# A change to a kernel

A Trainium2 kernel in raw Bass. Each change is traced through the code before it is run; then its result is given, and at the end why.

## The inputs

From the reference program:

~~~python
D_MODEL = 1024
BATCH = 1
SEQ = 128
DEPTH = 2
DEC_BATCH = 1
DEC_SEQ = 1024
PAST_LEN = 128
GRID_W = 64
HEAD_DIM = 64
D_POOL = D_MODEL // 4
D_ATTN = D_MODEL // 2
D_DELTA = D_MODEL // 4
D_MIX = D_POOL + D_ATTN + D_DELTA
POOL_WINDOWS = (2, 4, 8, 16)
N_POOL_GROUPS = 4
POOL_GROUP_DIM = D_POOL // N_POOL_GROUPS
N_Q_HEADS = D_ATTN // HEAD_DIM
N_KV_HEADS = 2
Q_PER_KV = N_Q_HEADS // N_KV_HEADS
D_KV = N_KV_HEADS * HEAD_DIM
N_DELTA_HEADS = D_DELTA // HEAD_DIM
CONV_K = 4
CHUNK = 64
Q_BLOCK = 128
ROPE_THETA = 10000.0
EPS = 1e-6
IN_WIDTHS = (D_POOL, D_POOL, D_ATTN, D_KV, D_KV, D_ATTN, 3 * D_DELTA, 2 * N_DELTA_HEADS, 2 * N_DELTA_HEADS, D_DELTA)
D_IN = sum(IN_WIDTHS)
kernel_name = "hybrid_pool_gqa_deltanet_diffusion_step"
~~~

The reference program's inputs, by name, type and shape:

~~~text
x_prompt: float32 [1, 128, 1024]
x_sample: float32 [1, 1024, 1024]
cache_attn_k: float32 [1, 2, 128, 2, 64]
cache_attn_v: float32 [1, 2, 128, 2, 64]
state_delta: float32 [1, 2, 2, 4, 64, 64]
c: float32 [1, 1024]
c_ctx: float32 [1024]
w_mod: float32 [2, 1024, 3072]
b_mod: float32 [2, 3072]
norm_pre: float32 [2, 1024]
norm_post: float32 [2, 1024]
w_in: float32 [2, 1024, 2832]
w_out: float32 [2, 1024, 1024]
pool_w: float32 [2, 4, 64, 64]
pool_scale: float32 [2, 256]
q_norm: float32 [2, 64]
k_norm: float32 [2, 64]
conv_w: float32 [2, 4, 768]
a_log: float32 [2, 2, 4]
dt_bias: float32 [2, 2, 4]
o_norm: float32 [2, 64]
~~~

## The kernel

This version passes the check below. Parts that the changes do not touch are left out, as marked.

~~~python
from contextlib import ExitStack
import math
import concourse.bass as bass
from concourse import mybir
F32 = mybir.dt.float32
F32R = mybir.dt.float32r
ALU = mybir.AluOpType
ACT = mybir.ActivationFunctionType
AX_X = mybir.AxisListType.X
AX_XY = mybir.AxisListType.XY
P = 128
DEPTH = 2
D = 1024
KD = D // P
N_LAT, N_CTX = 1024, 128
T = N_LAT + N_CTX
NT = T // P
CTX = NT - 1
GRP = 384
# ... lines 20 to 28 left out
CHUNKS = [(O_DELTA, WC, "delta"), (O_DELTA + WC, WC, "delta"), (O_DELTA + 2 * WC, WC, "delta"),
# ... lines 30 to 38 left out
N_MASK = 6
LEVELS = 6
CHUNK = 64
# ... lines 42 to 47 left out
class Sems:
    def __init__(self, nc, ctx, stage):
        self.nc, self.ctx, self.stage, self.all = nc, ctx, stage, []
    def __call__(self, name):
        s = self.ctx.enter_context(self.nc.semaphore(f"{self.stage}_{name}"))
        self.all.append(s)
        return s
def clear(nc, sems):
    with nc.Block() as block:
        @block.sync
        def _(sp):
            numbers = sorted(s.num for s in sems.all)
            first = numbers[0]
            for n, after in zip(numbers, numbers[1:] + [None]):
                if after != n + 1:
                    sp.sem_clear(range(first, n + 1))
                    first = after
# ... lines 65 to 70 left out
        last = nc.tensor.matmul(out, a_lo(i), b_hi(i), start=False, stop=(i == n - 1))
    return last
def load_x(nc, io, eng, l, t, dst, done):
    src = io["x_prompt"][0] if t == CTX else io["x_sample"][0, t * P:t * P + P, :]
# ... lines 75 to 82 stand in the diff
COLUMN_TURNS = {9: 4, 15: 6, 20: 8, 25: 10}
BORDER = 2368
W0_HOLE = 1536
def enter_memory(nc, m, l):
    with ExitStack() as ctx:
        def sb(name, shape, dt=F32):
            return ctx.enter_context(nc.sbuf_tensor(f"in_{name}_{l}", shape, dt))
        def both(name, shape):
            with nc.sbuf_tensor(f"in_{name}_{l}", shape, F32) as raw:
# ... lines 92 to 95 left out
            v["h_hi"] = sb("h_hi", [P, KD, T], F32R)
# ... lines 97 to 118 left out
            v["h_hi"] = sb("h_hi", [P, KD, T], F32R)
# ... lines 120 to 127 left out
def enter(nc, io, m, l, ctx, v, before=None):
    sem = Sems(nc, ctx, f"in{l}")
# ... lines 130 to 141 left out
    if l == 0:
        x = zf[:, 0:X_RING * D].rearrange("p (i d) -> p i d", d=D)
        xn = zf[:, X_RING * D:(X_RING + 2) * D].rearrange("p (i d) -> p i d", d=D)
        csil = zf[:, (X_RING + 2) * D:(X_RING + 2) * D + 32 * KD].rearrange("p (k c) -> p k c", c=32)
        cond = zf[:, (X_RING + 2) * D + 32 * KD:(X_RING + 2) * D + 34 * KD].rearrange("p (k c) -> p k c", c=2)
        wm = [zzf[:, 4 * D * i:4 * D * i + 4 * D].rearrange("p (k c) -> p k c", c=512) for i in range(2)]
        wg = zf[:, 0:4 * D].rearrange("p (k c) -> p k c", c=512)
        scratch = v["scratch"]
        sq = scratch[:, 0:D]
        mrow = [scratch[:, D + 512 * n:D + 512 * n + 512] for n in range(4)]
        mrow += 2 * [zf[:, X_RING * D + 512 * n:X_RING * D + 512 * n + 512] for n in range(4)]
        ss, rsq, mod = v["ss"], v["rsq"], v["mod"]
    else:
# ... lines 155 to 160 stand in the diff
    summed, root, scaled, x_turned, x_copied = (sem(n) for n in ("summed", "root", "scaled", "x_turned", "x_copied"))
    modulated, h_high, h_done, columns_read = (sem(n) for n in ("modulated", "h_high", "h_done", "columns_read"))
    w_in = [sem(f"w_in{i}") for i in range(2)]
    w1_high = sem("w1_high")
    g_out = [sem(f"g_out{i}") for i in range(3)]
    padded, lo_done, product, emptied = sem("padded"), sem("lo_done"), sem("product"), sem("emptied")
# ... lines 167 to 172 left out
    ps, h_hi, z, zc, zu = m["ps"], v["h_hi"], m["z"], m["zc"], m["zu"]
    w_dram = layer(io["w_in"], l).rearrange("(k p) n -> p k n", p=P)
    w_mod = [layer(io["w_mod"], i).rearrange("(k p) n -> p k n", p=P) for i in range(DEPTH)]
# ... lines 176 to 185 left out
    def h_low(k, tk):
        return in_h("h_lo", k, tk)
    def ring(n):
        return (n + 4 * l) % NB
    def w_parts(i):
        if l and i == 0:
            return v["first_w"], m["first_hi"], v["first_w_lo"]
        return wst[:, i % 2], w_hi[:, i % 2], w_lo[:, i % 2]
# ... lines 194 to 201 left out
    def units(kind, cols, first=False):
# ... lines 203 to 207 left out
    def products_before(i):
        return sum(len(units(kind, cols)) for _, cols, kind in CHUNKS[:i])
    first_of = {kind: products_before([k for _, _, k in CHUNKS].index(kind)) for kind in ("pool", "tokens")}
# ... lines 211 to 214 left out
    def loads_of(i):
        c0, cols, _ = CHUNKS[i]
        return [(0, c0, WC), (WC, O_BA, NBA)] if cols > WC else [(0, c0, cols)]
# ... lines 218 to 223 stand in the diff
        if l == 0:
            act.wait_ge(x_in[t % X_RING], 16 * (t // X_RING + 1))
            act.drain()
# ... lines 227 to 233 left out
    def x_root(pool, t):
        pool.wait_ge(summed, t + 1)
        nc.gpsimd.tensor_scalar(rsq[:, t:t + 1], ss[:, t:t + 1], 1.0 / D, EPS, ALU.mult, ALU.add)
        pool.drain()
        nc.gpsimd.tensor_tensor(rsq[:, t:t + 1], rsq[:, t:t + 1], m["mhalf"][:, 0:1], ALU.pow).then_inc(root, 1)
# ... lines 239 to 253 left out
    def x_copy(act, t):
        act.wait_ge(x_turned, t + 1)
        tk = slice(P * t, P * t + P)
        nc.scalar.activation(h_raw(slice(0, KD), tk), x_banks(t), ACT.Copy).then_inc(x_copied, 1)
    def modulate(dve, g, k):
        if l:
            dve.wait_ge(x_copied, 3 * g + 3)
        for tk, c in h_parts(g):
            last = nc.vector.tensor_scalar(h_raw(k, tk), h_raw(k, tk), m["scale"][:, l, k, c:c + 1],
                                           m["shift"][:, l, k, c:c + 1], ALU.mult, ALU.add)
        last.then_inc(modulated, 1)
# ... lines 265 to 272 left out
    def first_split(dve):
        raw, hi, lo = w_parts(0)
        dve.wait_ge(w_in[0], 16)
        nc.vector.tensor_copy(hi[:], raw[:])
        dve.drain()
        nc.vector.tensor_tensor(lo[:], raw[:], hi[:].bitcast(F32), ALU.subtract).then_inc(lo_done, 1)
    def sync(sp):
        def weights(i):
            if i >= 2 + l:
                sp.wait_ge(product, products_before(i - 1))
            elif l:
                before["all_multiplied"](sp)
            for at, c0, cols in loads_of(i):
                sp.dma_start(wst[:, i % 2, :, at:at + cols], w_dram[:, :, c0:c0 + cols]).then_inc(w_in[i % 2], 16)
        def gate_weights(n):
            part, half = divmod(n % 6, 2) if n >= 6 else (2, n - 4)
            if n >= 5:
                sp.wait_ge(mod_mm, n)
            c0 = D * part + 512 * half
            sp.dma_start(wg, w_mod[n // 6][:, :, c0:c0 + 512]).then_inc(wg_in, 16)
        stored = 0
        def gates(i):
            nonlocal stored
            c0, cols, kind = CHUNKS[i]
            for j, (b, g) in enumerate(units(kind, cols)):
                sp.wait_ge(emptied, products_before(i) + j + 1)
                sp.dma_start(io["gates"][GATE_BLOCK[c0] + b, :, GRP * g:GRP * g + GRP],
                             gate[:, stored % 3, :]).then_inc(g_out[stored % 3], 16)
# ... lines 301 to 307 stand in the diff
                    if i >= X_RING:
# ... lines 309 to 319 stand in the diff
            weights(2)
            gate_weights(6)
            gate_weights(7)
# ... lines 323 to 352 left out
        for i in range(3):
            sp.wait_ge(g_out[i], 16 * (stored // 3))
        sp.wait_ge(rows_out, 32)
# ... lines 356 to 364 stand in the diff
            pool.wait_ge(mod_mm, 4)
        else:
            before["all_added"](pool)
# ... lines 368 to 373 left out
        def windows(b):
# ... lines 375 to 377 left out
            pool.drain()
            half = top if b == 0 else slice(0, P)
            nc.gpsimd.tensor_tensor(wb[half, 0:UW - 3], wa[half, 0:UW - 3], wa[half, 2:UW - 1], ALU.add)
            pool.drain()
            if b == 1:
                nc.gpsimd.tensor_tensor(wa[:, 0:UW - 7], wb[:, 0:UW - 7], wb[:, 4:UW - 3], ALU.add)
                pool.drain()
                nc.gpsimd.tensor_tensor(wb[top, 0:UW - 15], wa[top, 0:UW - 15], wa[top, 8:UW - 7], ALU.add)
                pool.drain()
# ... lines 387 to 397 left out
            pool.drain()
            for s, i, u in parts():
                nc.gpsimd.tensor_tensor(u, s, u, ALU.subtract)
            pool.drain()
# ... lines 402 to 410 left out
        pool.drain()
        nc.gpsimd.tensor_tensor(ssd[:], ssd[:], m["mhalf"][:, 0:72].rearrange("p (t h) -> p t h", h=8), ALU.pow)
        pool.drain()
        nc.gpsimd.tensor_scalar(ssd[:, :, 0:4], ssd[:, :, 0:4], HD ** -0.5, None, ALU.mult)
        pool.drain()
# ... lines 416 to 428 left out
        pool.drain()
        nc.gpsimd.tensor_tensor(ssa[:], ssa[:], m["mhalf"][:, 0:90].rearrange("p (t h) -> p t h", h=10),
                                ALU.pow).then_inc(root_a, 1)
    def vector(dve, last_half=None):
        def split(i):
            raw, hi, lo = (w[:, :, 0:CHUNKS[i][1]] for w in w_parts(i))
            if l and i == 1:
                dve.wait_ge(w1_high, 1)
            else:
                dve.wait_ge(w_in[i % 2], landed(i))
                nc.vector.tensor_copy(hi, raw)
                dve.drain()
            nc.vector.tensor_tensor(lo, raw, hi.bitcast(F32), ALU.subtract).then_inc(lo_done, 1)
        def convolve(b):
# ... lines 443 to 446 left out
            for j in range(1, 4):
                dve.drain()
# ... lines 449 to 452 left out
        def decays():
# ... lines 454 to 458 left out
            dve.drain()
            nc.vector.tensor_scalar(na, sx, -1.0, None, ALU.mult)
            dve.drain()
# ... lines 462 to 464 left out
            dve.drain()
# ... lines 466 to 472 left out
            dve.drain()
            nc.vector.scalar_tensor_tensor(out=rest, in0=sp_[:, 0], scalar=-1.0, in1=m["gc"][:],
                                           op0=ALU.mult, op1=ALU.subtract)
            dve.drain()
# ... lines 477 to 481 left out
            dve.drain()
# ... lines 483 to 487 left out
        def rotary(t):
# ... lines 489 to 496 left out
            dve.drain()
# ... lines 498 to 503 left out
            for h0, h1, i in parts:
                nc.vector.tensor_tensor(q[:, h0:h1], ra[:, h0:h1],
                                        tab[:, i].unsqueeze(1).broadcast_to([P, h1 - h0, HD]), ALU.mult)
                for e in range(2):
                    nc.vector.tensor_tensor(
                        rb[:, h0:h1].rearrange("p h (d two) -> p h d two", two=2)[:, :, :, e],
                        ra[:, h0:h1].rearrange("p h (d two) -> p h d two", two=2)[:, :, :, 1 - e],
                        tab[:, 2 + i].rearrange("p (d two) -> p d two", two=2)[:, :, e].unsqueeze(1)
                        .broadcast_to([P, h1 - h0, HD // 2]), ALU.mult)
# ... lines 513 to 526 stand in the diff
            part, i = (2, 0) if n == 4 else (n // 2 - 3, 1)
            dve.wait_ge(mod_turned, n + 2)
            bias = m["b_mod"][i][:, KD * part:KD * part + KD].unsqueeze(2).broadcast_to([P, KD, 2])
            src = ps[:, 7, 0:2 * KD].rearrange("p (j c) -> p j c", c=2)
            dst = m["shift"][:, i] if part == 0 else mod[:]
            nc.vector.tensor_tensor(dst, src, bias, ALU.add).then_inc(columns_read, 1)
            if part == 0:
                return
            dve.drain()
            w = m["npre" if part == 1 else "npost"][i].unsqueeze(2).broadcast_to([P, KD, 2])
            if part == 1:
                nc.vector.scalar_tensor_tensor(out=m["scale"][:, i], in0=mod[:], scalar=1.0, in1=w, op0=ALU.add, op1=ALU.mult)
            else:
# ... lines 540 to 563 stand in the diff
                if k in (2, 3):
                    last_half(k - 2)
# ... lines 566 to 578 stand in the diff
        split(1)
        beside((4, False))
        dve.wait_ge(padded, 1)
        split(2)
# ... lines 583 to 598 left out
        for t in range(NT):
            dve.wait_ge(sq_d, t + 1)
            nc.vector.tensor_reduce(ssd[:, t, :], sqd.rearrange("p b (h d) -> p b h d", d=HD), AX_X,
                                    ALU.add).then_inc(ss_d, 1)
# ... lines 603 to 608 left out
        for t in range(NT):
            dve.wait_ge(sq_a, t + 1)
            nc.vector.tensor_reduce(ssa[:, t, :], sqa[t % 2], AX_X, ALU.add).then_inc(ss_a, 1)
# ... lines 612 to 615 left out
        for t in range(4):
            rotary(t)
        split(10)
        for t in range(4, NT):
# ... lines 620 to 640 stand in the diff
                                        m["masks"][:, M_SEL, 0:2], start=True, stop=True)
            last.then_inc(mod_turned, 1)
        def extra(n):
            if l == 0 and n in GATE_PRODUCTS:
                mod_product(GATE_PRODUCTS[n])
            if l == 0 and n in COLUMN_TURNS:
                first = COLUMN_TURNS[n]
                pe.wait_ge(mod_copied, first + 2)
                mod_turn(first, 7)
                mod_turn(first + 1, 7)
            if l == 0 and n in NEXT_PRODUCTS:
                mod_product(NEXT_PRODUCTS[n])
            if n == decay0:
                pe.wait_ge(tok_copied, NT)
                pe.wait_ge(decay_dve, 1)
                g = m["g"]
                for d in range(2):
                    nc.tensor.matmul(ps[:, 7, 36 * d:36 * d + 36].rearrange("p (t h) -> p t h", h=4),
                                     m["masks"][:, M_INCL + d, :], g[:, :, 4 * d:4 * d + 4], start=True, stop=True)
                for c in range(2):
                    last = nc.tensor.matmul(ps[:, 7, 72 + 72 * c:144 + 72 * c].rearrange("p (t h) -> p t h", h=8),
                                            m["masks"][:, M_HALF + c, :], g[:], start=True, stop=True)
                last.then_inc(decay_mm, 1)
            elif n == decay0 + 2:
                pe.wait_ge(decay_dve, 2)
                nc.tensor.transpose(ps[0:NT * 8, 6, 0:P], gc_mix[:].rearrange("p t x -> p (t x)"),
                                    m["ident"]).then_inc(rows_mm, 1)
            elif turn0 <= n < turn0 + NT:
                t = n - turn0
                if t == 0:
                    pe.wait_ge(silu_done, 6)
                    if l == 0:
                        pe.wait_ge(columns_read, 4)
                else:
                    pe.wait_ge(tok_copied, t)
                for b in range(6):
# ... lines 677 to 682 stand in the diff
                if name[0] == "x":
                    x_turn(pe, i)
                elif name[0] == "w":
                    mod_product(i)
                else:
                    mod_turn(i, 5)
        def side_by_side(g):
            _, hi, lo = w_parts(0)
            tk = slice(GRP * g, GRP * g + GRP)
# ... lines 692 to 697 left out
            for k in range(KD):
                pe.wait_ge(h_done, KD * g + k + 1)
                for a in range(2):
                    out, ch = ps[:, ring(2 * g + a), 0:GRP], slice(P * a, P * a + P)
                    nc.tensor.matmul(out, hi[:, k, ch], h_hi[:, k, tk], start=(k == 0), stop=False)
                    nc.tensor.matmul(out, hi[:, k, ch], h_low(k, tk), start=False, stop=False)
                    last = nc.tensor.matmul(out, lo[:, k, ch], h_hi[:, k, tk], start=False, stop=(k == KD - 1))
                    if k == KD - 1:
# ... lines 706 to 715 stand in the diff
                n = 2 * (T // GRP)
                continue
            for a, g in units(kind, cols, i == 0):
                if n >= NB:
                    pe.wait_ge(emptied, n - NB + 1)
                if kind == "tokens":
                    rows = slice(P * a, P * a + P)
                    last = split3(nc, ps[:, ring(n), 0:cols],
                                  lambda k: h_hi[:, k, rows], lambda k: h_low(k, rows),
                                  lambda k: hi[:, k, 0:cols], lambda k: lo[:, k, 0:cols], KD)
                else:
                    mc = min(P, cols)
# ... lines 728 to 735 stand in the diff
    def scalar(act):
        def extra(n):
            if n in silu_after:
                b = silu_after[n]
                act.wait_ge(conv_done, b + 1)
                nc.scalar.activation(zc[:, b, 0:CV], zc[:, b, 0:CV], ACT.Silu).then_inc(silu_done, 1)
            if n == decay0 - 3:
                act.wait_ge(ba_dve, 1)
                act.wait_ge(rows_in, 16)
                nc.scalar.activation(na, na, ACT.Exp)
                nc.scalar.activation(m["ea"][:], m["alog"], ACT.Exp)
                act.drain()
                nc.scalar.activation(sp_, na, ACT.Ln, bias=1.0).then_inc(ba_act, 1)
            elif n == decay0 + 1:
                act.wait_ge(decay_dve, 2)
                act.wait_ge(decay_mm, 1)
                for d in range(2):
                    nc.scalar.activation(m["eg"][:, :, 4 * d:4 * d + 4],
                                         ps[:, 7, 36 * d:36 * d + 36].rearrange("p (t h) -> p t h", h=4), ACT.Exp)
                nc.scalar.activation(m["ekd"][:], rest, ACT.Exp)
                for c in range(2):
                    for half in range(2):
                        src = ps[64 * half:64 * half + 64, 7, 72 + 72 * c:144 + 72 * c]
                        last = nc.scalar.activation(
                            m["egl"][64 * half:64 * half + 64, c].rearrange("p t d h -> p (t d h)"),
                            src.rearrange("p (x two) -> p x two", two=2)[:, :, half], ACT.Exp)
                last.then_inc(decay_act, 1)
            elif n == decay0 + 2:
                act.wait_ge(rows_mm, 1)
                nc.scalar.activation(gc_rows[:], ps[0:NT * 8, 6, 0:P], ACT.Copy).then_inc(rows_done, 1)
            elif turn0 <= n < turn0 + NT:
                t = n - turn0
                act.wait_ge(turned, t + 1)
                nc.scalar.activation(conv_tile(t, slice(0, 4)), ps[:, 6, :].rearrange("p (b c) -> p b c", c=P), ACT.Copy)
                nc.scalar.activation(conv_tile(t, slice(4, 6)), ps[:, 7, 0:256].rearrange("p (b c) -> p b c", c=P),
# ... lines 771 to 777 stand in the diff
            act.wait_ge(cleared, 2)
            for g in range(4):
                h = 64 * (g % 2)
# ... lines 781 to 783 left out
            nc.scalar.activation(csil[:, :, 0:2], cond, ACT.Silu).then_inc(csil_done, 1)
            x_square(act, 0)
            x_square(act, 1)
            for t in range(NT):
# ... lines 788 to 796 stand in the diff
                high_part(0, k)
            x_square(act, NT - 1)
            for k in range(5, KD):
                high_part(0, k)
            x_copy(act, NT - 2)
            for k in range(6):
                high_part(1, k)
# ... lines 804 to 806 left out
            raw, hi, _ = w_parts(1)
            act.wait_ge(w_in[1], landed(1))
            nc.scalar.activation(hi[:, :, 0:WC], raw[:, :, 0:WC], ACT.Copy).then_inc(w1_high, 1)
# ... lines 810 to 813 left out
        for i, (c0, cols, kind) in enumerate(CHUNKS):
            for a, g in units(kind, cols, i == 0):
                act.wait_ge(product, n + 1)
# ... lines 817 to 853 left out
POOL_BANKS = (0, 1, 2, 3, 6, 7)
def turn_tile(j):
    return CTX if j == 0 else j - 1
def scan_chunk(s, d):
    j, c2 = s // 2, s % 2
# ... lines 859 to 867 left out
def mix_and_project(nc, io, m, l, more):
    with ExitStack() as ctx:
        sem = Sems(nc, ctx, f"delta{l}")
        def sb(name, shape):
            return place_in.enter_context(nc.sbuf_tensor(f"delta_{name}_{l}", shape, F32))
# ... lines 873 to 875 left out
        m["of"] = of_memory.enter_context(nc.sbuf_tensor(f"of_{l}", [P, NT, 256], F32))
# ... lines 877 to 882 left out
        D = both("D", [P, 2, 2, CHUNK])
# ... lines 884 to 893 left out
        ps, local, of = m["ps"], m["local"], m["of"]
# ... lines 895 to 922 left out
        def heads(bank, off=0):
# ... lines 924 to 932 left out
        with nc.Block() as block:
            @block.sync
            def _(sp):
                def row_terms(j):
                    if j >= 3:
                        sp.wait_ge(gb_add, 2 * (j - 2))
                    for c in range(2):
                        sp.dma_start(GB[rows(c), j % 3], io["gc_rows"][c, turn_tile(j)].rearrange("x i -> (x i)")
                                     .partition_broadcast(CHUNK)).then_inc(gb_in[j % 3], 16)
                row_terms(0)
                row_terms(1)
                for d in range(2):
                    sp.dma_start(S[d][:, 2], layer(io["state_delta"], l)[4 * HD * d:4 * HD * d + 4 * HD, :]
                                 .rearrange("(pair x) v -> x pair v", x=P)).then_inc(s_in, 16)
                for j in range(2, STEPS):
                    row_terms(j)
                attn["cache"](sp)
                for d in range(2):
                    sp.wait_ge(s_done[d], 2)
                    sp.dma_start(layer(io["new_state"], l)[4 * HD * d:4 * HD * d + 4 * HD, :]
                                 .rearrange("(pair x) v -> x pair v", x=P), S[d][:, S_CTX]).then_inc(state_out_done, 16)
                sp.wait_ge(state_out_done, 32)
                attn["sync"](sp)
                out["sync"](sp, nxt)
                if nxt:
                    nxt["sync"](sp)
            @block.gpsimd
            def _(pool):
# ... lines 961 to 991 left out
                def first_level(j):
# ... lines 993 to 997 left out
                    pool.drain()
# ... lines 999 to 1022 left out
            def _(pe):
# ... lines 1024 to 1050 left out
                def phase(j, name):
# ... lines 1052 to 1058 left out
                    elif name == "gram":
                        pe.wait_ge(kq_out, j + 1)
                        for n in range(2):
                            for c in range(2):
                                for par in range(2):
                                    tk = slice(CHUNK * c, CHUNK * c + CHUNK)
# ... lines 1065 to 1128 left out
                for n in range(2 * (T // GRP)):
# ... lines 1130 to 1132 left out
                    bank = POOL_BANKS[n]
# ... lines 1134 to 1184 left out
            def _(act):
                def copy(dst, src, done):
                    nc.scalar.activation(dst, src, ACT.Copy).then_inc(done, 1)
                def phase(j, name):
                    t, jj = turn_tile(j), j % 2
                    if name == "kq":
                        act.wait_ge(kq_mm, j + 1)
                        copy(KQ[:, jj], ps[:, 4, :].rearrange("p (x c) -> p x c", c=P), kq_out)
                    elif name == "ex":
                        for d in range(2):
                            act.wait_ge(gb_add, 2 * j + d + 1)
                            nc.scalar.activation(D[d][:], D[d][:], ACT.Exp).then_inc(d_exp, 1)
                    elif name[0] == "x":
                        for d in range(2):
                            act.wait_ge(x_mm[d], 5 * j + int(name[1]))
                            copy(X[d][:], heads(d), x_out[d])
                    elif name in ("uw0", "uw1"):
                        d = int(name[2])
                        act.wait_ge(uw_mm[d], j + 1)
                        copy(UW[d][:], ps[:, 6 + d, :].rearrange("p (x h e) -> p x h e", x=2, h=4), uw_out[d])
                    elif name in ("gpq0", "gpq1"):
                        d = int(name[3])
                        act.wait_ge(gqp_mm[d], j + 1)
                        out = token_blocks(t, slice(0, 6)) if d == 0 else gq1[:, t]
                        copy(out.rearrange("p (c x) y -> p c x y", c=2)[:, :, 0:2],
                             ps[:, 6:8, 0:2 * P].rearrange("p c (x y) -> p c x y", y=P), gq_out[d])
                    elif name == "au":
                        act.wait_ge(au_mm, j + 1)
                        copy(of[:, t, :], ps[:, 6, 0:256], au_out)
                def pooled(n):
                    act.wait_ge(pool_mm, n + 1)
                    nc.scalar.activation(m["pbr"][:, n // 3, GRP * (n % 3):GRP * (n % 3) + GRP], ps[:, POOL_BANKS[n], 0:GRP], ACT.Copy,
                                         scale=m["psc"][l][:, n // 3:n // 3 + 1]).then_inc(pool_out, 1)
                nc.scalar.activation(warm[:], m["ident"][:, 0:1], ACT.Exp)
                phase(0, "kq")
                for n in range(2):
                    pooled(n)
                phase(0, "ex")
                for n in range(2, 6):
                    pooled(n)
                delta_order(phase, ("kq", "ex"))
                attn["scalar"](act, out, nxt)
                if nxt:
                    nxt["scalar"](act)
            @block.vector
            def _(dve):
                def phase(j, name):
                    t, jj = turn_tile(j), j % 2
                    if name == "gb":
# ... lines 1234 to 1239 left out
                        dve.drain()
# ... lines 1241 to 1304 left out
def attention_slots():
# ... lines 1306 to 1319 left out
    for p, b in enumerate(BASE):
        end = b + STEPS_OF[p] - 1
        at = end + (1 if p == 0 else 3)
# ... lines 1323 to 1335 left out
def attention(nc, io, m, l, ctx, memory, au_out, o_out, state_out_done):
    sem = Sems(nc, ctx, f"attn{l}")
    def sb(name, shape, dt=F32):
        return memory.enter_context(nc.sbuf_tensor(f"attn_{name}_{l}", shape, dt))
# ... lines 1340 to 1349 left out
        sem(n) for n in ("ones_done", "k_high", "k_split", "k_turned", "k_act", "k_copied", "q_high"))
# ... lines 1351 to 1356 left out
    ps, z, br, of = m["ps"], m["z"], m["br"], m["of"]
# ... lines 1358 to 1381 left out
        c0 = 256 * g + P * hp
# ... lines 1383 to 1491 left out
                nc.gpsimd.tensor_tensor(oss, oss, m["mhalf"][:, 0:36].rearrange("p (t h) -> p t h", h=4),
                                        ALU.pow).then_inc(o_root, 1)
# ... lines 1494 to 1499 left out
        def copied(what, dst, src, scale=1.0):
# ... lines 1501 to 1607 left out
    def tensor(pe, out, nxt):
        def work(item):
            if item[0] == "hi":
                query_turn(pe, *item[1:])
            elif item[0] == "lo":
                _, p, i = item
# ... lines 1614 to 1619 left out
            elif item[0] == "max":
                _, p, i, blk = item
                n, g = call_number[p, i, blk], i if p == 0 else PAIRS[p][1]
                bank = call_bank(n)
# ... lines 1624 to 1653 left out
                        last = nc.tensor.matmul(ps[HD * e:HD * e + HD, 7, :], m["ones"][:, 0:HD], src[:, e], start=(n == 0),
                                                stop=(n == len(parts) - 1))
# ... lines 1656 to 1663 left out
        def scores(n):
            p, kt = ATTN_STEPS[n]
            k = key_tile(p, kt)
            ks = slice(P * k, P * k + P)
# ... lines 1668 to 1702 left out
    def vector(dve, out, nxt):
        def maximum(p, i, blk):
            n, a = call_number[p, i, blk], ASKS.index((p, i))
            bank = call_bank(n)
# ... lines 1707 to 1715 left out
        def work(item):
            if item[0] == "max":
                maximum(*item[1:])
            elif item[0] == "recip":
                _, p, i = item
# ... lines 1721 to 1739 left out
            elif item[0] == "gate":
# ... lines 1741 to 1745 left out
                else:
                    k, c0, w = gate_columns(item)
# ... lines 1748 to 1754 left out
            elif item[0] == "osum":
                dve.wait_ge(o_sq, 1)
                nc.vector.tensor_reduce(oss, osq[:].rearrange("p t (h d) -> p t h d", d=HD), AX_X,
                                        ALU.add).then_inc(o_ss, 1)
            elif item[0] == "oscale":
# ... lines 1760 to 1762 left out
                nc.vector.tensor_tensor(o, o, oss[:, t].unsqueeze(2).broadcast_to([P, 4, HD]), ALU.mult).then_inc(o_ready, 1)
# ... lines 1764 to 1777 left out
    def first_columns_gated(eng):
        eng.wait_ge(gated, max(gate_items.index(("gate", 4)), gate_items.index(("gate", 5, 2))) + 1)
# ... lines 1780 to 1803 left out
def project_out(nc, io, m, l, ctx, attn, more):
    sem = Sems(nc, ctx, f"out{l}")
    def sb(name, shape, dt=F32):
        return ctx.enter_context(nc.sbuf_tensor(f"out_{name}_{l}", shape, dt))
    def both(name, shape):
        with nc.sbuf_tensor(f"out_{name}_{l}", shape, F32) as raw:
# ... lines 1810 to 1832 left out
    product, summed, root, scaled, added = (sem(n) for n in ("product", "summed", "root", "scaled", "added"))
    ps, br = m["ps"], m["br"]
# ... lines 1835 to 1857 left out
    def all_multiplied(eng):
        eng.wait_ge(product, NT + 1)
# ... lines 1860 to 1909 left out
    def scalar(act, copy_last_sum, nxt):
# ... lines 1911 to 1914 left out
        def squares(t):
            act.wait_ge(product, t + 1)
# ... lines 1917 to 1920 left out
            if t == NT - 1:
                nc.scalar.activation(y[t % 2][:, 0:512], ps[:, out_bank(t), :], ACT.Square, accum_out=half[:, 0:1])
                act.wait_ge(product, t + 2)
# ... lines 1924 to 1943 left out
    def gpsimd(pool, nxt):
        for t in range(NT):
            pool.wait_ge(summed, t + 1)
            if t == NT - 1:
                nc.gpsimd.tensor_tensor(ss[:, t:t + 1], half[:, 0:1], half[:, 1:2], ALU.add)
                pool.drain()
            nc.gpsimd.tensor_scalar(rs[:, t:t + 1], ss[:, t:t + 1], 1.0 / D, EPS, ALU.mult, ALU.add)
            pool.drain()
            nc.gpsimd.tensor_tensor(rs[:, t:t + 1], rs[:, t:t + 1], m["mhalf"][:, 0:1], ALU.pow).then_inc(root, 1)
            if t < NT - 1:
                pool.wait_ge(scaled, t + 1)
                pool.wait_ge(x_in[t % 2], 16 * (t // 2 + 1))
                nc.gpsimd.tensor_tensor(y[t % 2], y[t % 2], x[:, t % 2, :], ALU.add).then_inc(added, 1)
            if nxt:
                nxt["x_root"](pool, t)
    def vector(dve, normalize_last, nxt):
        def scale(t):
# ... lines 1961 to 1964 left out
        def last_half(i):
            t, part = NT - 1, slice(512 * i, 512 * i + 512)
# ... lines 1967 to 1971 left out
            dve.drain()
            nc.vector.tensor_tensor(y[t % 2][:, part], y[t % 2][:, part], x[:, t % 2, part], ALU.add).then_inc(added, 1)
# ... lines 1974 to 2007 left out
    def tensor(pe, last_sum, nxt):
        def products(t, k, halves):
            c0 = P * t
# ... lines 2011 to 2018 left out
        for t in range(NT):
# ... lines 2020 to 2023 left out
            if t == NT - 1:
                for i in range(2):
# ... lines 2026 to 2029 left out
                    last.then_inc(product, 1)
# ... lines 2031 to 2039 left out
            last.then_inc(product, 1)
# ... lines 2041 to 2045 left out
def build(nc, io):
    with ExitStack() as ctx:
        def sb(name, shape, dt=F32):
            return ctx.enter_context(nc.sbuf_tensor(name, shape, dt))
        m = {}
        masks = m["masks"] = sb("masks", [P, N_MASK, P])
        m["ident"] = masks[:, M_ID, :]
        m["mhalf"] = sb("mhalf", [P, 96])
        m["ps"] = ctx.enter_context(nc.psum_tensor("ps", [P, 8, 512], F32))
# ... lines 2055 to 2060 left out
        cols, rows = m["cols"], m["rows"]
# ... lines 2062 to 2066 left out
        with nc.sbuf_tensor("first_hi", [P, KD, WC], F32R) as first_hi:
# ... lines 2068 to 2070 left out
        with nc.sbuf_tensor("zz", [P, zw], F32) as zz:
            pass
        b_lo = sb("b_lo", [P, zw], F32R)
        m["b_lo"] = b_lo[:, 0:KD * T].rearrange("p (k t) -> p k t", t=T)
        m["br"] = zz[:, 0:6 * T].rearrange("p (k t) -> p k t", t=T)
# ... lines 2076 to 2092 stand in the diff
                @block.sync
                def _(sp):
                    first["sync"](sp)
                @block.gpsimd
                def _(pool):
                    first["gpsimd"](pool)
                @block.vector
                def _(dve):
                    first["vector"](dve)
                @block.tensor
                def _(pe):
                    first["tensor"](pe)
                @block.scalar
                def _(act):
                    first["scalar"](act)
            clear(nc, first["sems"])
        for l in range(DEPTH):
            more = enter_memory(nc, m, l + 1) if l + 1 < DEPTH else None
            with ExitStack() as part:
                with nc.sbuf_tensor(f"pbr_{l}", [P, 2, T], F32) as pbr:
# ... lines 2113 to 2115 left out
def shape_constants():
# ... lines 2117 to 2119 left out
    masks = [j == i, same & (j <= i), same & (j >= i)]
    masks += [(j < 64) & (i >= 0), (j >= 64) & (i >= 0), (j % 32 == i) & (i < 2)]
    masks = np.stack(masks, axis=1).astype(np.float32)
    j, i = np.arange(P)[:, None] % CHUNK, np.arange(CHUNK)[None, :]
    local = [j == i, np.where(j <= i, 0.0, -1e30), np.where(j >= i, 0.0, -1e30)]
# ... lines 2125 to 2129 left out
    local = np.stack([np.asarray(x, np.float32) for x in local], axis=1)
# ... lines 2131 to 2143 left out
def kernel(x_prompt, x_sample, cache_attn_k, cache_attn_v, state_delta, c, c_ctx, w_mod, b_mod, norm_pre, norm_post,
# ... lines 2145 to 2165 left out
    io = {n: nc.dram_tensor(f"in_{n}", v.shape, mybir.dt.from_np(v.dtype), kind="ExternalInput").ap() for n, v in arrays.items()}
    outs = {"y": (DEPTH, T, D), "new_k": (DEPTH, P, NKV * HD), "new_v": (DEPTH, P, NKV * HD),
            "new_state": (DEPTH, 2 * NDH * HD, HD)}
    for n, shape in outs.items():
        io[n] = nc.dram_tensor(f"out_{n}", shape, F32, kind="ExternalOutput").ap()
    io["gates"] = nc.dram_tensor("gates", (KD, P, T), F32, kind="Internal").ap()
    io["gc_rows"] = nc.dram_tensor("gc_rows", (2, NT, 8, CHUNK), F32, kind="Internal").ap()
# ... lines 2173 to 2178 left out
~~~

## The check

Each version is built for the chip and then run in the instruction-level simulator with its race detector on. The run must end, and the outputs must be finite and agree with the reference within bounds. A version can fail by a data race, a semaphore race, a deadlock, NaN or inf, wrong values, a read of memory that it has not written, or a refusal by the build. The simulator fills memory that was never written with NaN and refuses most reads of bytes that still belong to an earlier tile. The race detector takes semaphore waits and drains, with what follows from them, as order. Queue order serves between TensorE's matmuls and transposes, except in the row-tile case below; on another engine it does not order a compute instruction's write after an earlier compute instruction's read, whatever the distance. It also counts as data races, when nothing orders them, two engines on one PSUM bank and 32-partition quadrant, reads included; two matmuls from different row tiles of one tiling mode into one bank and quadrant; and two Pool instructions in which different Q7 cores both read or both write the same 16 partitions, the cores being counted from each operand's start partition. A wait on an engine's compute instruction covers its earlier compute instructions. Most reads of SBUF or PSUM bytes last written under another tensor's name are refused, padding included.

## Change 1, to the kernel above

~~~diff
--- before.py
+++ after.py
@@ -75,8 +75,10 @@
     if l:
         src = layer(io["y"], l - 1)[t * P:t * P + P, :]
     eng.dma_start(dst, src).then_inc(done, 16)
-LOADS = ["x0", "x1", "x2", "x3", "w0", "w1", "x4", "x5", "x6", "i0", "w2", "x7", "x8", "w3", "i1"]
-HEAD = ["x0", "x1", "x2", "x3", "w0", "x4", "w1", "c0", "x5", "x6", "c1", "w2", "x7", "x8", "c2", "w3", "c3"]
+LOADS = ["x0", "m0", "x1", "x2", "x3", "w0", "x4", "x5", "x6", "i0", "x7", "x8", "w2", "w1", "w3", "i1"]
+HEAD = ["x0", "x1", "x2", "x3", "w0", "x4", "x5", "c0", "x6", "x7", "x8", "w2", "c2"]
+MOD_ORDER = [0, 2, 1, 3]
+KH2 = KD // 2
 X_RING = 4
 GATE_PRODUCTS = {3: 4, 7: 5}
 NEXT_PRODUCTS = {10: 6, 13: 7, 16: 8, 19: 9, 21: 10, 23: 11}
@@ -155,6 +157,7 @@
         xn, ss, rsq = before["xn"], before["ss_next"], before["rsq_next"]
     x_in = [sem(f"x_in{i}") for i in range(X_RING)] if l == 0 else []
     wm_in = [sem(f"wm_in{i}") for i in range(2)] if l == 0 else []
+    const_in, local_in = (sem("const_in"), sem("local_in")) if l == 0 else (None, None)
     cond_in, vec_in, rows_in, poolw_in, wg_in = (sem(n) for n in ("cond_in", "vec_in", "rows_in", "poolw_in", "wg_in"))
     cleared, csil_done, mod_mm, mod_copied, mod_turned = (
         sem(n) for n in ("cleared", "csil_done", "mod_mm", "mod_copied", "mod_turned"))
@@ -218,6 +221,12 @@
     def landed(i):
         return 16 * sum(len(loads_of(j)) for j in range(i % 2, i + 1, 2))
     silu_after = {8: 0, 10: 1, 14: 2, 16: 3, 20: 4, 22: 5}
+    def h_order(g, k):
+        if l:
+            return KD * g + k + 1
+        return KH2 * (T // GRP) * (k // KH2) + KH2 * g + k % KH2 + 1
+    def mod_place(n):
+        return MOD_ORDER.index(n) if n < 4 else n
     def conv_tile(t, blocks):
         return zc[:, blocks, cv_col(t):cv_col(t) + P]
     def x_square(act, t):
@@ -301,7 +310,6 @@
                 stored += 1
         if l == 0:
             sp.dma_start(cond, io["cond"]).then_inc(cond_in, 16)
-            sp.dma_start(m["cols"][:], io["cols"].rearrange("l p c -> p l c")).then_inc(vec_in, 16)
             for name in LOADS:
                 i = int(name[1])
                 if name[0] == "x":
@@ -309,11 +317,18 @@
                         sp.wait_ge(scaled, i - X_RING + 1)
                     load_x(nc, io, sp, l, i, x[:, i % X_RING, :], x_in[i % X_RING])
                 elif name[0] == "w":
-                    if i >= 2:
-                        sp.wait_ge(mod_mm, i - 1)
-                    sp.dma_start(wm[i % 2], w_mod[0][:, :, 512 * i:512 * i + 512]).then_inc(wm_in[i % 2], 16)
+                    at = mod_place(i)
+                    if at >= 2:
+                        sp.wait_ge(mod_mm, at - 1)
+                    for h in range(2):
+                        ks = slice(KH2 * h, KH2 * h + KH2)
+                        sp.dma_start(wm[at % 2][:, ks, :], w_mod[0][:, ks, 512 * i:512 * i + 512]).then_inc(wm_in[at % 2], 16)
+                elif name[0] == "m":
+                    sp.dma_start(m["masks"][:], io["masks"]).then_inc(const_in, 16)
+                    sp.dma_start(m["cols"][:], io["cols"].rearrange("l p c -> p l c")).then_inc(vec_in, 16)
                 else:
                     weights(i)
+            sp.dma_start(m["local"][:], io["local"]).then_inc(local_in, 16)
             sp.wait_ge(scaled, NT)
             gate_weights(4)
             gate_weights(5)
@@ -356,9 +371,13 @@
         sp.wait_ge(poolw_in, 64)
         if l:
             before["stored"](sp)
+        else:
+            sp.wait_ge(local_in, 16)
     def gpsimd(pool):
         if l == 0:
+            nc.gpsimd.memset(m["mhalf"][:], -0.5)
             nc.gpsimd.memset(csil, 0.0).then_inc(cleared, 1)
+            pool.drain()
             nc.gpsimd.memset(m["poolw"][:], 0.0).then_inc(cleared, 1)
             for t in range(NT):
                 x_root(pool, t)
@@ -513,14 +532,32 @@
             dve.drain()
             nc.vector.tensor_tensor(q, q, rb, ALU.add)
         def mod_row(n):
-            dve.wait_ge(mod_mm, n + 1)
-            nc.vector.tensor_copy(mrow[n], ps[:, 6 + n % 2, :]).then_inc(mod_copied, 1)
-        def mod_columns(part, bank):
-            return (ps[:, bank, 2 * KD * part:2 * KD * part + 2 * KD].rearrange("p (j c) -> p j c", c=2),
-                    m["b_mod"][0][:, KD * part:KD * part + KD].unsqueeze(2).broadcast_to([P, KD, 2]))
+            dve.wait_ge(mod_mm, mod_place(n) + 1)
+            nc.vector.tensor_copy(mrow[n], ps[:, 6 + mod_place(n) % 2, :]).then_inc(mod_copied, 1)
+        def mod_columns(part, h):
+            c, j = 2 * KD * part + KD * h, KD * part + KH2 * h
+            return (ps[:, 5, c:c + KD].rearrange("p (j c) -> p j c", c=2),
+                    m["b_mod"][0][:, j:j + KH2].unsqueeze(2).broadcast_to([P, KH2, 2]))
+        def columns_of(h):
+            ks = slice(KH2 * h, KH2 * h + KH2)
+            dve.wait_ge(mod_turned, 2 * h + 2)
+            nc.vector.tensor_tensor(m["shift"][:, 0, ks], *mod_columns(0, h), ALU.add)
+            nc.vector.tensor_tensor(mod[:, ks], *mod_columns(1, h), ALU.add)
+            dve.drain()
+            nc.vector.scalar_tensor_tensor(out=m["scale"][:, 0, ks], in0=mod[:, ks], scalar=1.0,
+                                           in1=m["npre"][0][:, ks].unsqueeze(2).broadcast_to([P, KH2, 2]), op0=ALU.add, op1=ALU.mult)
+            dve.drain()
+        def prepared(blocks):
+            modulate(dve, *blocks[0])
+            for n, block in enumerate(blocks):
+                if n + 1 < len(blocks):
+                    modulate(dve, *blocks[n + 1])
+                low_part(*block)
+        def half_blocks(h, groups):
+            return [(g, k) for g in groups for k in range(KH2 * h, KH2 * h + KH2)]
         def low_part(g, k):
             tk = slice(GRP * g, GRP * g + GRP)
-            dve.wait_ge(h_high, KD * g + k + 1)
+            dve.wait_ge(h_high, h_order(g, k))
             nc.vector.tensor_tensor(h_low(k, tk), h_raw(k, tk), h_hi[:, k, tk].bitcast(F32),
                                     ALU.subtract).then_inc(h_done, 1)
         def next_columns(n):
@@ -540,24 +577,24 @@
                 nc.vector.tensor_tensor(m["gcol"][:, i], mod[:], w, ALU.mult)
             dve.drain()
         if l == 0:
+            nc.vector.memset(m["ones"], 1.0)
             for name in HEAD:
                 i = int(name[1])
                 if name[0] == "x":
                     x_scale(dve, i)
                 elif name[0] == "c":
                     mod_row(i)
-                if name == "x6":
+                if name == "x8":
                     split(0)
             dve.wait_ge(vec_in, 16)
-            dve.wait_ge(mod_turned, 4)
             dve.wait_ge(x_copied, NT)
-            nc.vector.tensor_tensor(m["shift"][:, 0], *mod_columns(0, 5), ALU.add)
-            nc.vector.tensor_tensor(mod[:], *mod_columns(1, 5), ALU.add)
-            dve.drain()
-            nc.vector.scalar_tensor_tensor(out=m["scale"][:, 0], in0=mod[:], scalar=1.0,
-                                           in1=m["npre"][0].unsqueeze(2).broadcast_to([P, KD, 2]), op0=ALU.add, op1=ALU.mult)
-            dve.drain()
-            groups = range(T // GRP)
+            columns_of(0)
+            prepared(half_blocks(0, (0, 1)))
+            mod_row(1)
+            prepared(half_blocks(0, (2,)))
+            mod_row(3)
+            columns_of(1)
+            prepared(half_blocks(1, range(T // GRP)))
         else:
             for k in range(KD):
                 low_part(0, k)
@@ -566,13 +603,7 @@
             x_scale(dve, NT - 1)
             for k in range(KD):
                 low_part(1, k)
-            groups = (2,)
-        for g in groups:
-            modulate(dve, g, 0)
-            for k in range(KD):
-                if k + 1 < KD:
-                    modulate(dve, g, k + 1)
-                low_part(g, k)
+            prepared([(2, k) for k in range(KD)])
         def beside(*rows):
             for n, columns in rows if l == 0 else ():
                 next_columns(n) if columns else mod_row(n)
@@ -620,21 +651,22 @@
             rotary(t)
     def tensor(pe):
         def mod_product(n):
-            if n < 4:
-                pe.wait_ge(wm_in[n % 2], 16 * (n // 2 + 1))
-            else:
+            at = mod_place(n)
+            if n >= 4:
                 pe.wait_ge(wg_in, 16 * (n - 3))
-            if n >= 2:
-                pe.wait_ge(mod_copied, n - 1)
+            if at >= 2:
+                pe.wait_ge(mod_copied, at - 1)
             if n >= 7 and n % 2:
                 pe.wait_ge(columns_read, (n - 5) // 2)
-            w = wm[n % 2] if n < 4 else wg
+            w = wm[at % 2] if n < 4 else wg
             for k in range(KD):
+                if n < 4 and k % KH2 == 0:
+                    pe.wait_ge(wm_in[at % 2], 32 * (at // 2) + 16 * (k // KH2) + 16)
                 q = 32 * (k % 4)
-                last = nc.tensor.matmul(ps[q:q + 32, 6 + n % 2, :], csil[:, k, :], w[:, k, :], start=(k < 4), stop=(k >= 4))
+                last = nc.tensor.matmul(ps[q:q + 32, 6 + at % 2, :], csil[:, k, :], w[:, k, :], start=(k < 4), stop=(k >= 4))
             last.then_inc(mod_mm, 1)
         def mod_turn(n, bank):
-            pe.wait_ge(mod_copied, n + 1)
+            pe.wait_ge(mod_copied, mod_place(n) + 1)
             col = 8 * n if n < 4 else 8 * (n % 2)
             for j in range(4):
                 last = nc.tensor.matmul(ps[:, bank, col + 2 * j:col + 2 * j + 2], mrow[n][:, P * j:P * j + P],
@@ -677,6 +709,7 @@
                     last = nc.tensor.transpose(ps[:, 6 + b // 4, P * (b % 4):P * (b % 4) + P], conv_tile(t, b), m["ident"])
                 last.then_inc(turned, 1)
         if l == 0:
+            pe.wait_ge(const_in, 16)
             pe.wait_ge(csil_done, 1)
             for name in HEAD:
                 i = int(name[1])
@@ -706,10 +739,44 @@
                         last.then_inc(product, 1)
                 if g < 2 and k == 1:
                     x_turn(pe, NT - 2 + g)
+        def by_halves():
+            _, hi, lo = w_parts(0)
+            def part(u, k):
+                a, g = u % 2, u // 2
+                out, ch, tk = ps[:, ring(u), 0:GRP], slice(P * a, P * a + P), slice(GRP * g, GRP * g + GRP)
+                pe.wait_ge(h_done, h_order(g, k))
+                nc.tensor.matmul(out, hi[:, k, ch], h_hi[:, k, tk], start=(k == 0), stop=False)
+                nc.tensor.matmul(out, hi[:, k, ch], h_low(k, tk), start=False, stop=False)
+                last = nc.tensor.matmul(out, lo[:, k, ch], h_hi[:, k, tk], start=False, stop=(k == KD - 1))
+                if k == KD - 1:
+                    last.then_inc(product, 1)
+            def together(g, ks):
+                for k in ks:
+                    part(2 * g, k)
+                    part(2 * g + 1, k)
+            together(0, range(KH2))
+            mod_product(1)
+            together(1, range(KH2))
+            mod_product(3)
+            mod_turn(1, 5)
+            for k in range(KH2):
+                part(4, k)
+            mod_turn(3, 5)
+            together(0, range(KH2, KD))
+            together(1, range(KH2, KD))
+            extra(3)
+            for k in range(KH2, KD):
+                part(4, k)
+            for k in range(KD):
+                part(5, k)
         n = 0
         for i, (c0, cols, kind) in enumerate(CHUNKS):
             pe.wait_ge(lo_done, i + 1)
             _, hi, lo = w_parts(i)
+            if l == 0 and i == 0:
+                by_halves()
+                n = 2 * (T // GRP)
+                continue
             if l and i == 0:
                 for g in range(T // GRP):
                     side_by_side(g)
@@ -728,8 +795,7 @@
                     ch, tk = slice(P * a, P * a + mc), slice(GRP * g, GRP * g + GRP)
                     last = split3(nc, ps[0:mc, ring(n), 0:GRP],
                                   lambda k: hi[:, k, ch], lambda k: lo[:, k, ch],
-                                  lambda k: h_hi[:, k, tk], lambda k: h_low(k, tk), KD,
-                                  (lambda k: pe.wait_ge(h_done, KD * g + k + 1)) if n in (0, 2, 4) else None)
+                                  lambda k: h_hi[:, k, tk], lambda k: h_low(k, tk), KD)
                 last.then_inc(product, 1)
                 extra(n)
                 n += 1
@@ -771,7 +837,7 @@
                                      ACT.Copy).then_inc(tok_copied, 1)
         def high_part(g, k):
             tk = slice(GRP * g, GRP * g + GRP)
-            act.wait_ge(modulated, KD * g + k + 1)
+            act.wait_ge(modulated, h_order(g, k))
             nc.scalar.activation(h_hi[:, k, tk], h_raw(k, tk), ACT.Copy).then_inc(h_high, 1)
         if l == 0:
             act.dma_start(m["rows"][:], layer(io["rows"], l).partition_broadcast(P)).then_inc(rows_in, 16)
@@ -788,9 +854,10 @@
                 if t + 2 < NT:
                     x_square(act, t + 2)
                 x_copy(act, t)
-            for g in range(T // GRP):
-                for k in range(KD):
-                    high_part(g, k)
+            for h in range(2):
+                for g in range(T // GRP):
+                    for k in range(KH2 * h, KH2 * h + KH2):
+                        high_part(g, k)
         else:
             before["all_multiplied"](act)
             for k in range(5):
@@ -2076,17 +2143,6 @@
         m["zc"] = zz[:, 0:6 * CW].rearrange("p (b c) -> p b c", c=CW)
         m["zu"] = zz[:, 6 * CW:zw].rearrange("p (b c) -> p b c", c=UW)
         m["zz"] = zz
-        const_in = ctx.enter_context(nc.semaphore("const_in"))
-        with nc.Block() as block:
-            @block.sync
-            def _(sp):
-                sp.dma_start(masks[:], io["masks"]).then_inc(const_in, 16)
-                sp.dma_start(m["local"][:], io["local"]).then_inc(const_in, 16)
-                sp.wait_ge(const_in, 32)
-            @block.vector
-            def _(dve):
-                nc.vector.memset(m["mhalf"][:], -0.5)
-                nc.vector.memset(m["ones"], 1.0)
         with ExitStack() as part:
             first = enter(nc, io, m, 0, part, enter_memory(nc, m, 0))
             with nc.Block() as block:
~~~

### Trace

1. Inventory in diff order.
 - LOADS and HEAD are reordered; MOD_ORDER=[0,2,1,3] and KH2=4 are new.
 - New semaphores are const_in and local_in.
 - h_order and mod_place are new.
 - SP: cols moves under name "m0" with masks. Each wm load becomes two DMAs on wm_in[at%2]. local is loaded after the list, and its wait is at the end of SP.
 - Pool: memset of mhalf, plus a drain.
 - DVE: mod_row uses mod_place, columns are made by halves from bank 5, and prepared() works over half blocks. ones is memset here.
 - PE: mod_product uses place and per-half waits, mod_turn uses place, const_in is waited on, and by_halves replaces the first chunk.
 - ACT: high_part follows h_order.
 - build: the constants block goes.

2. Do the constants still have writers before their readers? `pe.wait_ge(const_in, 16)` precedes every transpose and mod_turn, and masks is the only DMA on const_in. mhalf is memset on Pool, then `pool.drain()` comes before the first x_root. cols has `dve.wait_ge(vec_in, 16)` before columns_of. local is awaited by `sp.wait_ge(local_in, 16)`. ones is a DVE memset, and the printed readers are in the attention part, a later Block. Nothing printed reads too early.

3. HEAD for PE: x0 to x3, w0, x4, x5, c0, x6, x7, x8, w2, c2. Places are 0→0, 2→1, 1→2, 3→3, so the banks are 6, 7, 6, 7. mod_product(1) waits for mod_copied ≥ 1 (row 0 read from bank 6). mod_product(3) waits for ≥ 2 (row 2 read from bank 7). DVE copies in the order 0, 2, 1, 3 and the turns wait for 1, 2, 3, 4, so these agree.

4. Columns: turn n writes bank 5 at 8n to 8n+8. mod_columns(part,h) reads from 16·part+8h: 0 and 16 for h=0, and 8 and 24 for h=1. These are turns 0 and 2, then 1 and 3. mod_turned ≥ 2 and then ≥ 4 match that order. The bias slice is 8·part+4h, width 4, so the shapes are [P,4,2] on all operands.

5. Can mod_turn(1,5) write bank 5 while columns_of(0) reads it? The turn waits for mod_copied ≥ 3, an increment of mod_row(1), which DVE issues after columns_of(0); a wait covers earlier instructions, so it is ordered. part(5,0) writes ring(5), perhaps bank 5. It follows parts that waited for second-half h_done, hence columns_of(1). That is ordered too.

6. h_order: (0,0)=1, (0,3)=4, (1,0)=5, (2,3)=12, (0,4)=13, (2,7)=24. DVE runs half 0 groups 0, 1, then 2, then half 1. ACT uses the same loops. The prepared() lookahead modulates block n+1 before low_part n. mod_row(1) sits after eight low parts, and PE needs only those eight for together(0), mod_product(1) and together(1). mod_product(3) needs h_done ≤ 8 before it, so part(4,0), with h_done 9, can wait on DVE after mod_row(1). No cycle appears there.
 mod_turn(3,5) comes after part(4,0..3), and mod_row(3) after the low parts of group 2, so it is again satisfiable.

7. SP against PE: x4 waits for scaled 1; w2 at place 1 has no wait; w1 waits for mod_mm ≥ 1, w3 for ≥ 2. Both products stand in HEAD, and neither needs a later load. gate_weights(5) waits for mod_mm 5, supplied by extra(3) in by_halves, which calls mod_product(4). That needs wg_in 16 and mod_copied ≥ 3. No deadlock is seen.

8. Do later writes into zz (wm is zzf[0:8192]) meet products 1 and 3? ACT's emptying waits for product ≥ 1, which PE raises after mod_product(3). The padding waits for `mod_mm, 4`. Both are ordered. Whether h_lo or scratch lies over something live is in omitted lines and stays open.

9. Open accumulation groups: banks 0 to 4 hold partial sums while products use 6 and 7 and turns use 5. `start=True` clears its own bank only, so the sums survive.

10. The split wm load: for place 0, SP runs
 `sp.dma_start(wm[at % 2][:, ks, :], ...).then_inc(wm_in[at % 2], 16)` for h=0 and h=1 with nothing between. Both transfers are in flight, and both add 16 to wm_in[0]. PE then does `pe.wait_ge(wm_in[at % 2], 32 * (at // 2) + 16 * (k // KH2) + 16)`: at k=0 it waits for 16, at k=4 for 32.
 Does 16 mean that half 0 has landed? The Trainium skill's page "DMA: Bandwidth & Descriptors" says that with two DMAs in flight on one semaphore, a wait for the first's count can pass on the second's increments, and that completion is not FIFO per issuing engine. So the second half's increments can meet the wait for 16 while k=0..3 of wm[0] is still being written. The 32 threshold is sound, as it needs both.

11. Is anything else ordering the first half before the k=0 matmul? The PE waits before mod_product(0) are const_in, csil_done and x_turn's on scaled and x_copied. None follows from the wm transfer. At place 1 the same happens with wm_in[1] ≥ 16. At places 2 and 3 the waits are 48 and then 64, after an earlier total of 32: the same ambiguity, for 48.

12. How do other semaphores in the printed code compare? x_in has one per ring slot with `scaled` between reuses; wg_in loads are separated by mod_mm waits; multi-DMA semaphores poolw_in (64) and state_out_done (32) are awaited at their totals. The intermediate threshold on wm_in is of a different kind.

13. Weighing: indices, banks and deadlock checks hold. The certain finding is the wait on wm_in at 16 that either of two unordered increments can meet, on every schedule at the first mod_product. It is at once an unordered read of wm, but the mechanism is a semaphore wait met by different increments. The forecast is a semaphore race, with some doubt whether the detector treats two DMAs of one queue as ordered.

Verdict before the run: it fails with a semaphore race (chance of passing: 19 in 100).

### Result

The version failed with a semaphore race.

~~~text
SemaphoreRace: PE (I-825) waits for semaphore $104 in0_wm_in0 >= 16, which can be met by SP (I-59) (incremented it to 16) and also by SP (I-60) (incremented it to 32): on hardware the wait may pass after either.
~~~

## Trying a fix

Step 10 found it: SP I-59 and I-60 are the half loads for place 0, and PE I-825 is the k=0 wait of mod_product(0) on in0_wm_in0. A repair can count each half alone; the waits for 16 on wm_in[1] and for 48 need a repair too.

~~~diff
--- before.py
+++ after.py
@@ -157,5 +157,5 @@
         xn, ss, rsq = before["xn"], before["ss_next"], before["rsq_next"]
     x_in = [sem(f"x_in{i}") for i in range(X_RING)] if l == 0 else []
-    wm_in = [sem(f"wm_in{i}") for i in range(2)] if l == 0 else []
+    wm_in = [sem(f"wm_in{i}") for i in range(4)] if l == 0 else []
     const_in, local_in = (sem("const_in"), sem("local_in")) if l == 0 else (None, None)
     cond_in, vec_in, rows_in, poolw_in, wg_in = (sem(n) for n in ("cond_in", "vec_in", "rows_in", "poolw_in", "wg_in"))
@@ -323,5 +323,5 @@
                     for h in range(2):
                         ks = slice(KH2 * h, KH2 * h + KH2)
-                        sp.dma_start(wm[at % 2][:, ks, :], w_mod[0][:, ks, 512 * i:512 * i + 512]).then_inc(wm_in[at % 2], 16)
+                        sp.dma_start(wm[at % 2][:, ks, :], w_mod[0][:, ks, 512 * i:512 * i + 512]).then_inc(wm_in[2 * (at % 2) + h], 16)
                 elif name[0] == "m":
                     sp.dma_start(m["masks"][:], io["masks"]).then_inc(const_in, 16)
@@ -662,5 +662,5 @@
             for k in range(KD):
                 if n < 4 and k % KH2 == 0:
-                    pe.wait_ge(wm_in[at % 2], 32 * (at // 2) + 16 * (k // KH2) + 16)
+                    pe.wait_ge(wm_in[2 * (at % 2) + k // KH2], 16 * (at // 2) + 16)
                 q = 32 * (k % 4)
                 last = nc.tensor.matmul(ps[q:q + 32, 6 + at % 2, :], csil[:, k, :], w[:, k, :], start=(k < 4), stop=(k >= 4))
~~~

Each semaphore now counts one half of one slot: 16 at places 0 and 1, 32 at places 2 and 3. Its second load is issued only after mod_mm shows that the slot's earlier product, with both its waits, is over. Two more semaphores are small against the 256 on the core, of which some are reserved. The remaining risk is a fault hidden behind this one, chiefly an overlap in left-out memory lines, since products 1 and 3 now run later beside the h tiles. Chance of passing: 85 in 100.

The patched version passed the check.

The pass confirms that a semaphore for each slot and half removes the fault, and that the memory overlap the forecast feared does not show in the simulator; the patched version was not run on a chip. The patch cures the fault. Both half loads stay in flight together and PE can still start on the first half, so nothing is given up. No run tested the waits of the other slot or of the later places alone.

## Why change 1 failed

The Trainium skill's page "DMA: Bandwidth & Descriptors" gives the rule: a transfer's up to 16 engines finish independently, so two DMAs in flight may not share a semaphore whose intermediate count is awaited. A chip would be harmed: the first matmuls could read part of `wm` before it lands. Before the change each load was one DMA, and the slot's next load followed `sp.wait_ge(mod_mm, i - 1)`, by which PE had waited for the first.

The trace in hindsight. The forecast was right. Steps 10 and 11 decided it and hold. The message names only `in0_wm_in0`, so what step 11 adds for `wm_in[1]` and for 48 was not reported by a run. Step 11's account of x_turn's wait, step 9's banks 0 to 4 and step 5's ring(5) rest on left-out lines. Step 8's open doubt about memory overlays, and the deadlock checks of steps 6 and 7, are settled for the simulator by the patched version's pass. Step 13's doubt about DMAs of one queue is settled for this wait by the message: the checker does not order the increments of these two DMAs.

To carry over. When one load is split into several DMAs on one semaphore, check every wait below their total: unless a wait separates the DMAs, each part awaited on its own needs its own semaphore.
